# A change to a kernel

A Trainium2 kernel in Tile. Each change is traced through the code before it is run; then its result is given, and at the end why.

## The inputs

From the reference program:

~~~python
D_MODEL = 1024
BATCH = 1
SEQ = 256
DEPTH = 1
D_PLE = 256
M_HEADS = 4
M_QK = 128
M_V = 256
M_WIDTH = M_HEADS * M_V
M_CHUNK = 64
CONV_W = 4
A_HEADS = 8
A_DH = 64
A_WIDTH = A_HEADS * A_DH
IDX_HEADS = 8
IDX_DH = 64
TOPK_MAX = 256
Q_BLOCK = 128
REL_BUCKETS = 32
REL_MAX_DIST = 128
D_MIX = M_WIDTH + A_WIDTH
EPS = 1e-6
PROJ_SIZES = [
    M_HEADS * M_QK,
    M_HEADS * M_QK,
    M_WIDTH,
    M_WIDTH,
    M_WIDTH,
    2 * M_HEADS,
    A_WIDTH,
    A_WIDTH,
    A_WIDTH,
    A_WIDTH,
    IDX_HEADS * IDX_DH,
    IDX_DH,
    IDX_HEADS,
]
PROJ_TOTAL = int(sum(PROJ_SIZES))
SPLIT_POINTS = [int(v) for v in np.cumsum(PROJ_SIZES)[:-1]]
DEPTH_2 = 2
N_MIXERS = 4
GATHER_CHUNK = 16
MAX_POS_OFFSET = 4096
MLA_HEADS = 8
MLA_NOPE = 128
MLA_ROPE = 64
MLA_V = 128
MLA_Q_RANK = 256
MLA_KV_RANK = 256
ROPE_BASE = 10000.0
MOBA_HEADS = 8
MOBA_HD = 128
MOBA_BLOCK = 256
MOBA_TOPK = 3
NSA_HEADS = 8
NSA_GROUPS = 2
NSA_HD = 128
NSA_CMP_LEN = 32
NSA_CMP_STRIDE = 16
def setup_inputs(seed=0):
    out = dict(first_inputs(seed))
    for name, value in second_inputs(seed + 1).items():
        if name != "x":
            out[name + "_2"] = value
    return out
def setup_inputs(seed=0):
    import zlib
    import numpy as np
    out = dict(_drawn_inputs(seed))
    spreads = {}
    factors = {'ffn_conv_b_2': 8.0, 'mla_q_norm_2': 8.0, 'mla_kv_norm_2': 8.0}
    for name, (base, spread) in spreads.items():
        noise = np.random.default_rng([zlib.crc32(name.encode()), seed]).standard_normal(out[name].shape)
        drawn = base * np.exp(spread * noise) if base else spread * noise
        out[name] = __import__('jax').numpy.asarray(drawn.astype(out[name].dtype))
    for name, factor in factors.items():
        out[name] = (out[name] * factor).astype(out[name].dtype)
    return out
~~~

## The kernel

This version passes the check below. Parts that the changes do not touch are left out, as marked.

~~~python
import math
from contextlib import ExitStack, nullcontext
import numpy as np
import concourse.bass as bass
import concourse.tile as tile
from concourse import mybir
F32 = mybir.dt.float32
F32R = mybir.dt.float32r
I32 = mybir.dt.int32
AF = mybir.ActivationFunctionType
ALU = mybir.AluOpType
AX = mybir.AxisListType
PSUM = bass.MemoryType.PSUM
DRAM = bass.MemoryType.DRAM
P = 128
S = 256
D = 1024
KD = D // P
F = 2816
NF = F // P
BIG = 1.0e30
EPS = 1e-6
LN_EPS = 1e-5
ALPHA = 4.0 ** 0.25
N512 = (slice(0, 512), slice(512, 1024))
TAIL = (slice(0, 512), slice(512, 768), slice(768, 1024))
WARM = 15
LATE = 3
NW, NR = 4, 6
PS_BUFS = {"A": 4, "M": 3, "V": 1}
def blk(ap):
    return ap.rearrange("p (b c) -> p b c", b=2)
def rev(ap):
    return blk(ap)[:, :, ::-1]
class G:
    def __init__(self, ctx, tc, a):
        self.tc, self.nc, self.a = tc, tc.nc, a
        pool = lambda n, **kw: ctx.enter_context(tc.tile_pool(name=n, bufs=1, **kw))
        self.cp = pool("cp")
        self.sp = pool("stream")
        self.rp = pool("res")
        self.pp = pool("pp", space=PSUM)
        self.dp = pool("dp", space=DRAM)
        self.modrow = {}
        self.pending, self.marks, self.fed = None, [], {}
        self.queue, self.early, self.have = [], [], set()
        self.ahead = None
    def ps(self, name, tag):
        return self.pp.tile([P, 512], F32, tag=tag, bufs=PS_BUFS[tag], name="ps_" + name)
    def t1(self, name, dt=F32):
        return self.wk.tile([P, S], dt, tag="t1", bufs=18, name=name)
    def t3(self, name, dt=F32):
        return self.wk.tile([P, 3 * P], dt, tag="t3", bufs=8, name=name)
    def b2(self, name, dt=F32):
        return self.wk.tile([P, 512], dt, tag="b2", bufs=8, name=name)
    def b4(self, name):
        return self.wk.tile([P, D], F32, tag="b4", bufs=2, name=name)
    def col(self, n, name):
        return self.rp.tile([P, n], F32, tag=f"col{n}", bufs=16, name=name)
    def xt(self, name):
        return self.rp.tile([P, D], F32, tag="xt", bufs=2, name=name)
    def b4r(self, name):
        return self.wk.tile([P, D], F32, tag="row", bufs=3, name=name)
    def row(self, src, name):
        t = self.b4r("row_" + name)
        self.nc.sync.dma_start(t, src.to_broadcast([P, D]))
        return t
    def quad(self, name, dt=F32R):
        t = self.rp.tile([P, 4, S], dt, tag="xq", bufs=8, name=name)
        return [t[:, k, :] for k in range(4)]
    def xs(self, name):
        h, l = (sum((self.quad(f"{name}{p}{i}") for i in range(2)), []) for p in "hl")
        return list(zip(h, l))
    def bg(self, n=1, tensor=True):
        while self.queue and (n or self.queue[0][1] is None):
            load, mm, add, fin = self.queue.pop(0)
            if mm is None:
                fin()
                continue
            (mm if tensor else add)(self.early.pop(0) if self.early else load())
            n -= 1
    def fetch(self, n):
        while n and self.queue and self.queue[0][1] is None:
            self.queue.pop(0)[3]()
        units = [q for q in self.queue if q[1] is not None]
        for load, *_ in units[len(self.early):n]:
            self.early.append(load())
    def units(self, n):
        for _ in range(n):
            if self.queue and self.queue[0][1] is not None:
                load, mm, *_ = self.queue.pop(0)
                mm(self.early.pop(0) if self.early else load())
    def bg_to(self, i, m):
        while (i, m) not in self.have:
            self.bg()
    def flush(self):
        todo, self.pending = self.pending, None
        if todo is not None:
            todo()
    def after_marks(self, ctx):
        for ins in self.marks:
            ctx.enter_context(self.tc.issue_after(ins.ins))
    def raw(self, name):
        return self.sp.tile([P, 2 * D], F32, tag="raw", bufs=NR, name="raw_" + name)
    def wload(self, w, k0, nk, c0, n, name):
        raw = self.raw(name)
        rv = raw[:, 0:nk * n].rearrange("p (k c) -> p k c", k=nk)
        self.nc.sync.dma_start(rv, w[k0 * P:(k0 + nk) * P, c0:c0 + n].rearrange("(k p) c -> p k c", p=P))
        return rv
    def split(self, src, name, spare=False):
        shape = src.shape[1:]
        n = int(np.prod(shape))
        if spare:
            t = self.sp.tile([P, 2 * D], F32R, tag="raw", bufs=NR, name="ws_" + name)
            hv, lv = t[:, 0:n], t[:, D:D + n]
        else:
            h, l = (self.sp.tile([P, D], F32R, tag=t, bufs=NW, name=f"{t}_{name}") for t in ("wh", "wl"))
# ... lines 118 to 123 left out
    def hilo(self, src, name, to=None):
        h, l = to or (self.t1(name + "h", F32R), self.t1(name + "l", F32R))
        self.nc.scalar.copy(h, src)
        self.last = self.nc.vector.tensor_tensor(l, src, h.bitcast(F32), op=ALU.subtract)
        return h, l
    def mm3(self, ps, wh, wl, xh, xl, start, stop, chk=False):
        T = self.nc.tensor
        T.matmul(ps, wh, xh, start=start, stop=False, skip_group_check=chk)
        T.matmul(ps, wh, xl, start=False, stop=False, skip_group_check=chk)
        T.matmul(ps, wl, xh, start=False, stop=stop, skip_group_check=chk)
    def mm3t(self, ps, xh, xl, wh, wl, start, stop):
        T = self.nc.tensor
        T.matmul(ps, xh, wh, start=start, stop=False)
        T.matmul(ps, xh, wl, start=False, stop=False)
        return T.matmul(ps, xl, wh, start=False, stop=stop)
    def proj(self, w, c0, n, x, name, tag="M", korder=None):
        K = len(x)
# ... lines 141 to 152 left out
    def proj_tok(self, w, c0, n, x, out, name, tick):
        K = len(x)
        for c in range(0, n, 512):
# ... lines 156 to 166 left out
            for tb in range(2):
                self.nc.scalar.copy(out[tb][:, c:c + 512], pst[tb])
    def halves(self, load, ks, x, acc, width, name, ends, done=None, fill=0, by_column=False, pre=None, spare=0):
        ws = {}
        for i, k in enumerate(ks):
# ... lines 172 to 175 left out
        if pre is not None:
            pre()
        self.fetch(fill)
        orders = []
        for tb in range(2):
            cols = list(enumerate(width[tb]))
            late = ks if by_column and tb else ks[-2:]
            orders.append([(k, n, c) for k in ks[:-len(late)] for n, c in cols] + [(k, n, c) for n, c in cols for k in late])
        ins = self.turned = None
        for tb in range(2):
            t = slice(tb * P, (tb + 1) * P)
            first = ins
            for i, (k, n, c) in enumerate(orders[tb]):
                with ExitStack() as ctx:
                    if first is not None and done is not None:
                        ctx.enter_context(self.tc.issue_after(first.ins))
                        if self.turned is not None and not by_column and i >= len(orders[tb]) - LATE:
                            ctx.enter_context(self.tc.issue_after(self.turned.ins))
                    wh, wl = ws[k]
                    ins = self.mm3t(acc(tb, n), x[k][0][:, t], x[k][1][:, t], wh[:, c], wl[:, c], k == ends[0], k == ends[1])
            if tb == 0:
                self.flush()
            if done is not None and tb == 0:
                done(0)
        if fill:
            with self.tc.issue_after(ins.ins):
                self.units(fill)
        if done is not None:
            self.pending = lambda: done(1)
    def tokens(self, w, x, groups, acc, done, name, c0=0, width=None, fill=0, by_column=False, pre=None, load=None, spare=0, each=None):
        width = (N512, TAIL) if by_column else (width or N512,) * 2
        load = load or self.loader(w, c0, width[0][-1].stop, name)
        for ks in groups:
            end = (done, fill, by_column, pre) if ks is groups[-1] else (None, 0, False, None, spare)
            self.halves(load, ks, x, acc, width, name, (groups[0][0], groups[-1][-1]), *end)
            spare = 0
            if each is not None and ks is not groups[-1]:
                each()
    def loader(self, w, c0, n, name):
        got = {}
        def load(k):
            if k not in got:
                k0 = k - k % 2
                rv = self.wload(w, k0, 2, c0, n, f"{name}{k0}")
                got[k0], got[k0 + 1] = rv[:, 0, :], rv[:, 1, :]
            return got[k]
        return load
    def pair(self, name, tag="A", third="M"):
        got = {}
        def acc(tb, n, w=512):
            if (tb, n) not in got:
                got[tb, n] = self.ps(f"{name}{tb}{n}", tag if n < 2 else third)
            return got[tb, n][:, 0:w]
        return acc
    def rsqrt(self, v, name, gain=1.0):
        n = v.shape[-1]
        y = self.col(n, name + "y")
        if gain != 1.0:
            self.nc.vector.tensor_scalar(y, v, 1.0 / (gain * gain), None, op0=ALU.mult)
            v = y
        self.nc.gpsimd.tensor_tensor(y, v, self.mhalf[:, 0:n], op=ALU.pow)
        return y
    def softmax(self, lg, pr, ps, mb, scale, name):
        V = self.nc.vector
        c = self.col(2, "sm" + name)
        V.tensor_tensor_reduce(lg, ps, mb, -scale, 3.0e38, op0=ALU.add, op1=ALU.min, accum_out=c[:, 0:1])
        self.nc.scalar.activation(pr, lg, AF.Exp, bias=c[:, 0:1], scale=-1.0, accum_out=c[:, 1:2])
        r = self.col(1, "smr" + name)
        V.reciprocal(r, c[:, 1:2])
        self.smr = V.tensor_scalar(pr, pr, r, None, op0=ALU.mult)
    def colsum(self, ps, q, src, c, start, stop):
        self.nc.tensor.matmul(ps[32 * q:32 * q + 32, c:c + S], self.ones[:, 0:32], src, start=start, stop=stop,
                              skip_group_check=True, tile_position=(0, 32 * q))
    def transposed(self, src, name, tag="M"):
        out = []
        for q in range(2):
            ps = self.ps(f"{name}{q}", tag)
            for j in range(4):
                k = 4 * q + j
                self.nc.tensor.transpose(ps[:, j * P:(j + 1) * P], src[:, k * P:(k + 1) * P], self.ident)
            out.append(ps)
        return out
    def feed(self, src, tbs, ks, scale, shift, x, name):
        A, V = self.nc.scalar, self.nc.vector
        n = P * len(tbs)
        per = 512 // n
        for i, k in enumerate(ks):
# ... lines 263 to 269 left out
            tt = self.wk.tile([P, S], F32, tag="ft", bufs=2, name=f"{name}f{tbs[0]}{k}")[:, 0:n]
# ... lines 271 to 278 left out
    def mask(self, name, fill, base, cm, step, cmp=ALU.is_ge, pool=None):
        t = (pool or self.cp).tile([P, P], F32, tag=name, name=name)
        self.nc.gpsimd.memset(t, 0.0)
        self.nc.gpsimd.affine_select(t, t, [[step, P]], cmp, fill, base=base, channel_multiplier=cm)
        return t
    def rows(self, parts, name, queue=None):
        t = self.wk.tile([P, P], F32, tag="rows", bufs=3, name="rows" + name)
        n = 0
        for r in parts:
            (queue or self.nc.sync).dma_start(t[n:n + r.shape[0], :], r)
            n += r.shape[0]
        return t, n
    def columns(self, rows, name, tag):
        nc, (t, n) = self.nc, rows
        ps = self.ps("cols" + name, tag)
        nc.tensor.transpose(ps[:, 0:n], t[0:n, :], self.ident[0:n, 0:n])
        c = self.cp.tile([P, n], F32, tag="cols" + name, name="cols" + name)
        nc.vector.tensor_copy(c, ps[:, 0:n])
        return c
def vec(ap, s):
    return ap.rearrange(s, p=P)
def setup_first(g):
    nc, a = g.nc, g.a
    g.ident = g.mask("ident", 1.0, 0, 1, -1, cmp=ALU.not_equal)
    g.mhalf = g.cp.tile([P, 8], F32, tag="mhalf", name="mhalf")
    nc.gpsimd.memset(g.mhalf, -0.5)
    g.ones = g.cp.tile([P, P], F32, tag="ones", name="ones")
    nc.gpsimd.memset(g.ones, 1.0)
def setup_block1(g):
# ... lines 308 to 314 left out
    g.gbias = wk.tile([16, 1], F32, tag="gbias", name="gbias")
# ... lines 316 to 320 left out
    rb = wk.tile([32, 8], F32, tag="rb", name="rb")
    nc.sync.dma_start(oh, a["buckets"])
    nc.sync.dma_start(rb, a["rel_bias"])
    ps = g.ps("relb", "A")
    nc.tensor.matmul(ps[0:8, 0:384], rb, oh, start=True, stop=True)
    row = g.t3("relrow")[0:8]
    nc.vector.tensor_copy(row, ps[0:8, 0:384])
    scr = g.dp.tile([8, 384], F32, tag="relscr", name="relscr")
# ... lines 329 to 334 left out
def setup_block2(g):
    nc, a, cp = g.nc, g.a, g.cp
    V, A = nc.vector, nc.scalar
# ... lines 338 to 351 left out
    g.c = cp.tile([P, KD], F32, tag="c", name="c")
    V.scalar_tensor_tensor(g.c, th, 1.0, cc, op0=ALU.add, op1=ALU.mult)
def rope_tables(g):
    nc, a, cp = g.nc, g.a, g.cp
    V, A, G_ = nc.vector, nc.scalar, nc.gpsimd
# ... lines 357 to 360 left out
    invf = cp.tile([P, 1], F32, tag="invf", name="invf")
    nc.sync.dma_start(invf, a["inv_freq"])
    ang = g.t1("ang")
    V.tensor_scalar(ang, posb, invf, None, op0=ALU.mult)
# ... lines 365 to 368 left out
    for name, turn, add in (("cos", 0.25, math.pi / 2), ("sin", 0.0, 0.0)):
# ... lines 370 to 380 left out
        t = cp.tile([P, S], F32, tag=name, name=name)
        A.activation(t, r, AF.Sin)
        g.trig.append(t)
    g.perm = cp.tile([P, P], F32, tag="perm", name="perm")
# ... lines 385 to 388 left out
    g.cm2 = cp.tile([P, S], F32, tag="cm2", name="cm2")
    G_.memset(g.cm2, 0.0)
    G_.affine_select(g.cm2[:, P:S], g.cm2[:, P:S], [[-1, P]], ALU.is_ge, -BIG, base=0, channel_multiplier=1)
    poc = cp.tile([P, 2], I32, tag="poc", name="poc")
    with nc.allow_non_contiguous_dma("one column of positions"):
        nc.sync.dma_start(poc, a["positions_2"][0].rearrange("(b p) -> p b", p=P))
    pocf = cp.tile([P, 2], F32, tag="pocf", name="pocf")
    g.tc.keep_in_program_order(V.tensor_copy(pocf, poc))
    g.dist = []
    for tb in range(2):
        n = (tb + 1) * P
        d = cp.tile([P, n], F32, tag=f"dist{tb}", name=f"dist{tb}")
# ... lines 401 to 406 left out
def block1(g):
    nc, a = g.nc, g.a
    V, A, T, G_ = nc.vector, nc.scalar, nc.tensor, nc.gpsimd
# ... lines 410 to 413 left out
    with g.tc.manual_schedule():
        for tb in range(2):
# ... lines 416 to 420 left out
        def parts_w(k, n, e):
            c, o = k // 2, slice(512 * (k % 2), 512 * (k % 2 + n))
            if k % 2 == 0 and e == 0:
                ws.append([g.sp.tile([P, D], F32R, tag=t, bufs=NW, name=f"{t}_ixq{c}") for t in ("wh", "wl")])
            hv, lv = (t[:, o] for t in ws[c])
            src = raws[c].rearrange("p k c -> p (k c)")[:, o]
            if e == 0:
                A.copy(hv, src)
            else:
                V.tensor_tensor(lv, src, hv.bitcast(F32), op=ALU.subtract)
# ... lines 431 to 436 left out
        for tb in range(2):
# ... lines 438 to 449 left out
        for _ in range(WARM):
            T.matmul(warm[:, 0:P], g.ident, g.ident, start=True, stop=True)
        g.norm_in = g.columns(norm_in, "n", "M")
        pst = [g.ps(f"xtr{i}", "A") for i in range(4)]
        def trans(k, tb):
            o = (k % 2) * S + tb * P
            T.transpose(pst[k // 2][:, o:o + P], xs[tb][:, k * P:(k + 1) * P], g.ident)
# ... lines 457 to 461 left out
        for k in range(KD):
# ... lines 463 to 473 left out
            for e, f in ((0, 0), (0, 1), (1, 0)):
                for i in range(4):
                    o = pix[i // 2][:, (i % 2) * S:(i % 2 + 1) * S]
                    c = 512 * (k % 2) + P * i
                    T.matmul(o, ws[k // 2][e][:, c:c + P], u[k][f], start=k == 0 and (e, f) == (0, 0) and i % 2 == 0,
                             stop=k == KD - 1 and (e, f) == (1, 0), skip_group_check=True)
        for i in range(4):
            V.tensor_copy(rev(ixq[i]), blk(pix[i // 2][:, (i % 2) * S:(i % 2 + 1) * S]))
# ... lines 482 to 501 left out
    mv = [g.b4(f"mv{tb}") for tb in range(2)]
    done = {}
    ha0, nums = [], []
    def side():
        ps = g.ps("grow", "A")
        T.matmul(ps[0:4, 0:S], g.ident[0:16, 8:12], g16, start=True, stop=True)
        T.matmul(ps[0:4, S:2 * S], g.ident[0:16, 12:16], g16, start=True, stop=True)
        for tb in range(2):
            psw = g.ps(f"iwt{tb}", "A")
# ... lines 511 to 517 left out
        V.tensor_tensor(r2, r2, fr, op=ALU.min)
        A.activation(r2, r2, AF.Exp)
        A.activation(r2, r2, AF.Ln, bias=1.0)
        V.tensor_scalar(r1, fr, 0.0, None, op0=ALU.min)
        V.tensor_tensor(r1, r1, r2, op=ALU.subtract)
        V.tensor_tensor_scan(Bc, r1, g.zero4, 0.0, op0=ALU.add, op1=ALU.add)
        V.tensor_tensor(ar, li, Bc, op=ALU.subtract)
        V.tensor_tensor_scan(Mx, ar, ar, 0.0, op0=ALU.max, op1=ALU.max)
        V.tensor_tensor(bm, Bc, Mx, op=ALU.add)
        mscr = g.dp.tile([4, S], F32, tag="mscr", name="mscr")
# ... lines 528 to 532 left out
        for tb in range(2):
            n = (tb + 1) * P
            sc = g.t1(f"sc{tb}")
            for h in range(8):
                ps = g.ps(f"sc{tb}_{h}", "A")
                T.matmul(ps[:, 0:n], ixq[h // 2][:, tb * P:(tb + 1) * P], ik[h % 2][:, 0:n], start=True, stop=True)
                r = g.t1(f"scr{tb}_{h}")
                A.activation(r[:, 0:n], ps[:, 0:n], AF.Relu)
# ... lines 541 to 550 left out
        for tb in range(2):
            T.transpose(ps[:, tb * 8:tb * 8 + 4], ar[:, tb * P:(tb + 1) * P], g.ident[0:4, 0:4])
            T.transpose(ps[:, tb * 8 + 4:tb * 8 + 8], bm[:, tb * P:(tb + 1) * P], g.ident[0:4, 0:4])
        gcol = g.wk.tile([P, 2, 8], F32, tag="gcol", name="gcol")
        V.tensor_copy(gcol, ps[:, 0:16].rearrange("p (b c) -> p b c", b=2))
        en = g.wk.tile([P, 2, 4], F32, tag="en", name="en")
# ... lines 557 to 568 left out
        for tb in range(2):
# ... lines 570 to 573 left out
            neg.append(ng)
        while "av" not in done:
            yield
        prs, pts = {}, {}
        for st in range(10):
            h = st
            if h < 8:
# ... lines 581 to 583 left out
                for tb in (0, 1):
                    n, off = (tb + 1) * P, tb * P
                    T.matmul(ps[:, off:off + n], aq[h // 2][lo:lo + 64, tb * P:n], ak[h // 2][lo:lo + 64, 0:n], start=True, stop=True)
                for tb in (0, 1):
                    n, off = (tb + 1) * P, tb * P
# ... lines 589 to 600 left out
            if 0 <= h < 8:
                lo = 64 * (h % 2)
                hav = g.ps(f"hav{h}", "A")
                c = slice(P * (h // 2), P * (h // 2 + 1))
                T.matmul(hav[:, 0:S], av[0][:, c], pts[h][:, 0:S], start=True, stop=False, skip_group_check=True)
                T.matmul(hav[:, P:S], av[1][:, c], pts[h][:, S:S + P], start=False, stop=True, skip_group_check=True)
                if h % 2 == 0:
                    ha0.append(g.t1(f"ha0{h // 2}"))
                A.copy(ha0[-1][lo:lo + 64, :], hav[lo:lo + 64, 0:S])
            yield
        while "mv" not in done:
            yield
        pws, sqs = [], []
        for st in range(5):
            h = st
            if h < 4:
                q, k = mqk[h], mqk[4 + h]
                pss = g.ps(f"ms{h}", "A")
                T.matmul(pss[:, 0:S], k[:, 0:P], q, start=True, stop=True)
                T.matmul(pss[:, S:S + P], k[:, P:S], q[:, P:S], start=True, stop=True)
                wt = g.t3(f"wt{h}")
                G_.affine_select(wt[:, 0:S], mb_[:, h, :], [[1, S]], ALU.is_ge, BIG, base=0, channel_multiplier=-1)
# ... lines 623 to 629 left out
            if h >= 0:
                pw = pws[h]
                psn = g.ps(f"mn{h}", "A")
                for vv in range(2):
                    c = 256 * h + 128 * vv
                    T.matmul(psn[:, vv * S:(vv + 1) * S], mv[0][:, c:c + P], pw[:, 0:S], start=True, stop=False, skip_group_check=True)
                    T.matmul(psn[:, vv * S + P:(vv + 1) * S], mv[1][:, c:c + P], pw[:, S:S + P], start=False, stop=True, skip_group_check=True)
                sq, nm = g.b2(f"msq{h}"), g.b2(f"mnum{h}")
                A.activation(sq, psn, AF.Square)
# ... lines 639 to 645 left out
        for h in range(4):
            g.colsum(pd, h, pws[h][:, 0:S], 0, True, False)
        for h in range(4):
            T.matmul(pd[32 * h:32 * h + 32, P:S], g.ones[:, 0:32], pws[h][:, S:S + P], start=False, stop=True, skip_group_check=True,
                     tile_position=(0, 32 * h))
        for e in range(2):
# ... lines 652 to 661 left out
        den, var = (g.wk.tile([P, 2, 4], F32, tag=n, name=n) for n in ("den", "mvar"))
        V.tensor_scalar(den, stc[:, 0], -1.0, None, op0=ALU.mult)
        V.tensor_tensor(den, stc[:, 0], den, op=ALU.max)
        V.tensor_tensor(den, den, en, op=ALU.max)
        V.scalar_tensor_tensor(den, den, EPS, den, op0=ALU.mult, op1=ALU.mult)
# ... lines 667 to 671 left out
        for tb in range(2):
# ... lines 673 to 676 left out
        for h in range(4):
            pb = g.ps(f"mrb{h}", "A")
            T.matmul(pb[:, 0:S], g.ident[0:4, h:h + 1].to_broadcast([4, P]), rrow, start=True, stop=True)
            for vv in range(2):
                t = nums[h][:, vv * S:(vv + 1) * S]
# ... lines 682 to 684 left out
    iw = g.wk.tile([P, 2, 8], F32, tag="iw", name="iw")
    steps = side()
    n_tick = [0]
    def tick():
        next(steps, None)
        n_tick[0] += 1
        if n_tick[0] >= 16 and n_tick[0] % 2 == 0 and (0, 2) not in g.have:
            g.bg(tensor=n_tick[0] < 24)
# ... lines 693 to 701 left out
    g.proj_tok(w, 5128, 512, u, av, "av", tick)
    done["av"] = 1
    cw = g.conv_w
    mqk = g.quad("mq", F32) + g.quad("mk", F32)
# ... lines 706 to 714 left out
        V.scalar_tensor_tensor(mqk[i], th, 1.0, y, op0=ALU.add, op1=ALU.mult)
        tick()
    g.proj_tok(w, 1024, 1024, u, mv, "mv", tick)
    done["mv"] = 1
    mix = [None] * 12
    for i, ps in g.proj(w, 5640, 4, u, "az"):
        th, z = g.t1(f"azt{i}"), g.t1(f"azs{i}")
        A.activation(th, ps, AF.Tanh, scale=0.5)
        V.scalar_tensor_tensor(z, th, 1.0, ps, op0=ALU.add, op1=ALU.mult)
        V.scalar_tensor_tensor(z, ha0[i], 0.5, z, op0=ALU.mult, op1=ALU.mult)
# ... lines 725 to 737 left out
        V.scalar_tensor_tensor(th, th, 1.0, ps, op0=ALU.add, op1=ALU.mult)
        V.scalar_tensor_tensor(th, to[i], 1.0, th, op0=ALU.add, op1=ALU.mult)
# ... lines 740 to 746 left out
        for tb in range(2):
# ... lines 748 to 751 left out
    def pdone(tb):
        for n, c in enumerate(N512):
            A.copy(pw[tb][:, c], pacc(tb, n))
    g.tokens(a["w_ple"][0], pT, [[0, 1]], pacc, pdone, "pw")
    g.flush()
    rope_tables(g)
    hl = g.xs("hl")
    wacc = g.pair("wo")
    def hdone(tb):
        for n, c in enumerate(N512):
            V.tensor_tensor(xt[tb][:, c], xt[tb][:, c], wacc(tb, n), op=ALU.add)
        pst = g.transposed(xt[tb], f"hT{tb}")
        t = slice(tb * P, (tb + 1) * P)
        for k in range(KD):
            o = pst[k // 4][:, (k % 4) * P:(k % 4 + 1) * P]
            A.copy(hl[k][0][:, t], o)
            V.tensor_tensor(hl[k][1][:, t], o, hl[k][0][:, t].bitcast(F32), op=ALU.subtract)
    g.tokens(a["w_out"][0], mix, [[8, 9], [10, 11], [0, 1], [2, 3], [4, 5, 6, 7]], wacc, hdone, "wo",
             each=lambda: g.bg(tensor=False))
    return xt, hl, pw
def gated(g, xt, hl, pw):
    nc, a = g.nc, g.a
    V, A = nc.vector, nc.scalar
# ... lines 775 to 778 left out
    aff = affine(g, "af0", g.norm_final, None, g.mod[0][1], g.mod[0][0])
    def done(tb):
        h, ss = xt[tb], g.col(2, f"fss{tb}")
        for n, c in enumerate(N512):
            th = g.b2(f"pgt{tb}{n}")
            A.activation(th, gacc(tb, n), AF.Tanh, scale=0.5)
            V.scalar_tensor_tensor(th, th, 1.0, pw[tb][:, c], op0=ALU.add, op1=ALU.mult)
            V.scalar_tensor_tensor(h[:, c], th, 0.5, h[:, c], op0=ALU.mult, op1=ALU.add)
            ia = A.activation(th, h[:, c], AF.Square, accum_out=ss[:, n:n + 1])
        v = g.col(1, f"fnv{tb}")
        V.tensor_scalar(v, ss[:, 0:1], ss[:, 1:2], D * EPS, op0=ALU.add, op1=ALU.add)
        r = g.rsqrt(v, f"fnr{tb}", 32.0)
        iv = V.tensor_scalar(h[:, 0:512], h[:, 0:512], r, None, op0=ALU.mult)
        if tb == 0:
            g.marks = [ia, iv]
        A.mul(h[:, 512:1024], h[:, 512:1024], r)
        out.emit(g, h, tb, aff)
    g.tokens(a["w_ple_gate"][0], hl, [[0, 1], [2, 3, 4, 5, 6, 7]], gacc, done, "pg")
    out.rows = nf, None
    return out
def modulation(g):
    nc, a = g.nc, g.a
    V, T = nc.vector, nc.tensor
    g.mod = [[None] * 6, [None] * 6]
    for i in range(2):
        for m in (1, 0, 2, 4, 3, 5):
            def load(k, i=i, m=m):
                return g.wload(a["mod_w_2"][i], k, 2, D * m, D, f"mod{i}{m}{k}")
            st = {"ps": None, "acc": None, "tensor": 0}
            def quads(st, lhs, v, stop, i=i, m=m):
                start = st["ps"] is None
                if start:
                    st["ps"] = g.ps(f"mod{i}{m}", "V")[:, 0:S]
                for j in range(4):
                    T.matmul(st["ps"][32 * j:32 * j + 32, :], lhs, v[:, S * j:S * j + S], start=start, stop=stop,
                             skip_group_check=True, tile_position=(0, 32 * j))
            def mm(rv, k, st=st, quads=quads):
                for e in range(2):
                    st["tensor"] += 1
                    quads(st, g.c[:, k + e:k + e + 1].to_broadcast([P, 32]), rv[:, e], st["tensor"] == KD)
            def add(rv, k, st=st, i=i, m=m):
                for e in range(2):
                    c = g.c[:, k + e:k + e + 1]
                    if st["acc"] is None:
                        st["acc"] = g.rp.tile([P, D], F32, tag="modacc", bufs=1, name=f"modacc{i}{m}")
                        nc.scalar.mul(st["acc"], rv[:, e], c)
                    else:
                        nc.vector.scalar_tensor_tensor(st["acc"], rv[:, e], c, st["acc"], op0=ALU.mult, op1=ALU.add)
            def fin(i=i, m=m, st=st, quads=quads):
                if st["acc"] is not None:
                    quads(st, g.ones[:, 0:32], st["acc"], True)
                t, mb = (g.rp.tile([P, S], F32, tag=n, name=f"{n}{i}{m}") for n in ("modr", "modb"))
                src = g.a["mod_b_2"]
# ... lines 832 to 835 left out
                pt = g.ps(f"modt{i}{m}", "V")
                for b in range(2):
                    T.transpose(pt[:, b * P:(b + 1) * P], t[:, b * P:(b + 1) * P], g.ident)
                c = g.cp.tile([P, KD], F32, tag=f"mod{i}{m}", name=f"mod{i}{m}")
                V.tensor_copy(c.rearrange("p (j b) -> p b j", b=2), pt[:, 0:S].rearrange("p (b j r) -> p b j r", b=2, j=4)[:, :, :, 0])
                g.mod[i][m] = c
                if m in (2, 5):
                    scr = g.dp.tile([1, D], F32, tag=f"modscr{i}{m}", name=f"modscr{i}{m}")
# ... lines 844 to 846 left out
            for k in range(0, KD, 2):
                g.queue.append((lambda k=k, f=load: f(k), lambda rv, k=k, f=mm: f(rv, k), lambda rv, k=k, f=add: f(rv, k), None))
            g.queue.append((None, None, None, fin))
def affine(g, name, gain, shift, scale, offset):
    V = g.nc.vector
    s1, b1 = g.col(8, name + "s"), g.col(8, name + "b")
    V.scalar_tensor_tensor(s1, scale, 1.0, gain, op0=ALU.add, op1=ALU.mult)
    if shift is None:
        V.tensor_copy(b1, offset)
    else:
        V.scalar_tensor_tensor(b1, scale, 1.0, shift, op0=ALU.add, op1=ALU.mult)
        V.tensor_tensor(b1, b1, offset, op=ALU.add)
    return s1, b1
class Norm:
    def __init__(self, g, name):
        self.g, self.name = g, name
        self.x = g.xs(name)
        self.r = [None, None]
    def emit(self, g, xh, tb, aff):
        self.r[tb] = xh
        lo, hi = list(range(4)), list(range(4, KD))
        todo = [((1,), lo), ((0,), hi), ((1,), hi)] if tb else [((0,), lo)]
        for tbs, ks in todo:
            g.feed(self.r, tbs, ks, *aff, self.x, self.name)
    def residual(self):
        def step(t, row, op):
            def run(ins):
                with self.g.tc.issue_after(ins.ins):
                    self.g.nc.vector.tensor_tensor(t, t, row, op=op)
            return run
        gain, shift = self.rows
        todo = []
        for tb in range(2):
# ... lines 880 to 883 left out
def residual_moments(g, name, z, acc, cols, scale, after):
    V = g.nc.vector
# ... lines 886 to 896 left out
def rstd(g, name, var):
    v = g.col(1, f"{name}v")
    g.nc.vector.tensor_scalar(v, var, LN_EPS, None, op0=ALU.add)
    return g.rsqrt(v, f"{name}r")
def resid_ln(g, i, j, prev, nxt, name):
    nc, a = g.nc, g.a
    V, A = nc.vector, nc.scalar
    scale = g.row(g.modrow[i, (2, 5)[j]], name + "m")
    gain, shift = (g.row(a[n][i, j:j + 1, :], name + n) for n in ("ln_g_2", "ln_b_2"))
    out = Norm(g, name)
    aff = affine(g, name + "a", g.ln_g[:, i, j, :], g.ln_b[:, i, j, :], *nxt)
    def done(tb, acc):
        z, h = prev[tb], f"{name}{tb}"
        cols = TAIL if tb and j == 0 else N512
        after = g.marks if tb else ()
        mean, var = residual_moments(g, h, z, lambda n: acc(tb, n), cols, scale, after)
        r = rstd(g, h, var)
        nr = g.col(1, f"{h}nr")
        iv = V.scalar_tensor_tensor(nr, mean, -1.0, r, op0=ALU.mult, op1=ALU.mult)
        V.tensor_scalar(z[:, 0:512], z[:, 0:512], mean, r, op0=ALU.subtract, op1=ALU.mult)
        A.activation(z[:, 512:1024], z[:, 512:1024], AF.Identity, bias=nr, scale=r)
        if tb == 0:
            g.marks = [iv]
        out.emit(g, z, tb, aff)
    out.rows = gain, shift
    return out, done
def last_ln(g, prev):
    nc, a = g.nc, g.a
    V, A = nc.vector, nc.scalar
    scale = g.row(g.modrow[1, 5], "endm")
    gain, shift = (g.row(a[n][1, 1:2, :], "end" + n) for n in ("ln_g_2", "ln_b_2"))
    marks = []
    def done(tb, acc):
        z, h = prev[tb], f"end{tb}"
        cols = TAIL if tb else N512
        mean, var = residual_moments(g, h, z, lambda n: acc(tb, n), cols, scale, marks)
        r = rstd(g, h, var)
        if tb:
            for c in cols:
                V.scalar_tensor_tensor(z[:, c], z[:, c], mean, gain[:, c], op0=ALU.subtract, op1=ALU.mult)
        else:
            nr = g.col(1, f"{h}nr")
            marks.append(V.scalar_tensor_tensor(nr, mean, -1.0, r, op0=ALU.mult, op1=ALU.mult))
        for c in cols:
            o = z[:, c]
            if tb:
                V.scalar_tensor_tensor(o, o, r, shift[:, c], op0=ALU.mult, op1=ALU.add)
            else:
                A.activation(o, o, AF.Identity, bias=nr, scale=r)
                nc.gpsimd.tensor_tensor(o, o, gain[:, c], op=ALU.mult)
                nc.gpsimd.tensor_tensor(o, o, shift[:, c], op=ALU.add)
            (nc.sync if tb else nc.scalar).dma_start(g.out[0, tb * P:(tb + 1) * P, c], o)
    return done
def heads(g, name, logits, bias, scale, vtok, tag, fill, n=8):
    T, A = g.nc.tensor, g.nc.scalar
    prs, pts, out = {}, {}, g.xs(name + "o")
    for st in range(n + 2):
        h = st
        if h < n:
            ps = g.ps(f"{name}lg{h}", "A")
            lg, prs[h] = g.t3(f"{name}ls{h}"), g.t3(f"{name}pr{h}")
            for tb in (0, 1):
                logits(h, ps[:, tb * P:tb * P + (tb + 1) * P], tb)
            for tb in (0, 1):
                s = slice(tb * P, tb * P + (tb + 1) * P)
                g.softmax(lg[:, s], prs[h][:, s], ps[:, s], bias[tb], scale(h), f"{name}{h}{tb}")
        fill(st)
        h = st - 1
        if 0 <= h < n:
            pst = g.ps(f"{name}pt{h}", "A")
            for e in range(3):
                T.transpose(pst[:, e * P:(e + 1) * P], prs[h][:, e * P:(e + 1) * P], g.ident)
            pts[h] = g.t3(f"{name}pT{h}")
            A.copy(pts[h], pst[:, 0:3 * P])
        h = st - 2
        if 0 <= h < n:
            po = g.ps(f"{name}o{h}", tag)
            c = slice(h * P, (h + 1) * P)
            T.matmul(po[:, 0:S], vtok[0][:, c], pts[h][:, 0:S], start=True, stop=False, skip_group_check=True)
            T.matmul(po[:, P:S], vtok[1][:, c], pts[h][:, S:S + P], start=False, stop=True, skip_group_check=True)
            g.hilo(po[:, 0:S], f"{name}o{h}", out[h])
    return out
def mla(g, x, ln, early):
    nc, a = g.nc, g.a
    V, A, T = nc.vector, nc.scalar, nc.tensor
    w = a["mla_w_in_2"][0]
    cuts = [slice(0, 256), slice(256, 576)]
    lacc = g.pair("lat")
    cq, ck = [[(g.t1(f"{n}h{k}", F32R), g.t1(f"{n}l{k}", F32R)) for k in range(2)] for n in ("cq", "ck")]
    kx = g.t1("krx")
    def done(tb):
        pk, pq = lacc(tb, 1, 320), lacc(tb, 0, 256)
        ss = g.col(2, f"lss{tb}")
        junk = g.b2(f"lsq{tb}")
        A.activation(junk[:, 0:S], pk[:, 0:S], AF.Square, accum_out=ss[:, 0:1])
        ia = A.activation(junk[:, S:2 * S], pq, AF.Square, accum_out=ss[:, 1:2])
        V.tensor_scalar(ss, ss, 256.0 * EPS, None, op0=ALU.add)
        r = g.rsqrt(ss, f"lr{tb}", 16.0)
        lt = g.b4(f"lt{tb}")[:, 0:640]
        V.tensor_scalar(lt[:, 0:S], pk[:, 0:S], r[:, 0:1], None, op0=ALU.mult)
        iv = V.tensor_scalar(lt[:, S:2 * S], pq, r[:, 1:2], 192.0 ** -0.5, op0=ALU.mult, op1=ALU.mult)
        if tb == 0:
            g.marks = [ia, iv]
        for e in range(2):
            A.copy(lt[:, 512 + 64 * e:576 + 64 * e], pk[:, S:320])
        p1, p2 = g.ps(f"ltT{tb}", "M"), g.ps(f"ltR{tb}", "M")
        t = slice(tb * P, (tb + 1) * P)
        for e in range(5):
            T.transpose((p1[:, e * P:(e + 1) * P] if e < 4 else p2[:, 0:P]), lt[:, e * P:(e + 1) * P], g.ident)
        for e, (h_, l_) in enumerate(ck + cq):
            w_ = g.lat_norm[:, (2 + e) % 4:(2 + e) % 4 + 1]
            o = p1[:, e * P:(e + 1) * P]
            A.mul(h_[:, t], o, w_)
            V.scalar_tensor_tensor(l_[:, t], o, w_, h_[:, t].bitcast(F32), op0=ALU.mult, op1=ALU.subtract)
        A.copy(kx[:, t], p2[:, 0:P])
    def loads(hf):
        rv = g.wload(a["mla_w_ukv_2"][0], 0, 2, 1024 * hf, 1024, f"ukv{hf}")
        raw = g.raw(f"uq{hf}")[:, 0:2 * 768].rearrange("p (k c) -> p k c", k=2)
        for k in range(2):
            src = a["mla_w_uq_2"][0][k * P:(k + 1) * P, 768 * hf:768 * hf + 768].rearrange("p (h c) -> p h c", h=4)
            nc.sync.dma_start(raw[:, k, 0:512].rearrange("p (h c) -> p h c", h=4), src[:, :, 0:P])
            nc.sync.dma_start(raw[:, k, 512:768].rearrange("p (h c) -> p h c", h=4), src[:, :, P:192])
        return rv, raw
    acc = lambda tb, n: lacc(tb, n, (256, 320)[n])
    first = []
    g.tokens(w, x, [[0, 1, 2, 3], [4, 5, 6, 7]], acc, done, "lat", width=cuts, fill=4, pre=lambda: first.append(loads(0)))
    g.flush()
    rest = early()
    def rope(src, name):
        ps = g.ps(name + "rp", "A")
        T.matmul(ps[:, 0:S], g.perm, src, start=True, stop=True)
        t, u = g.t1(name + "rc"), g.t1(name + "rs")
        nc.gpsimd.tensor_tensor(t, src, g.trig[0], op=ALU.mult)
        V.tensor_tensor(u, ps[:, 0:S], g.trig[1], op=ALU.mult)
        nc.gpsimd.tensor_tensor(t, t, u, op=ALU.add)
        return t
    krr = rope(kx, "kr")
    kr = [g.t1(f"krz{e}") for e in range(2)]
    for e in range(2):
        o = 64 * (1 - e)
        nc.gpsimd.memset(kr[e][o:o + 64, :], 0.0)
        A.copy(kr[e][64 * e:64 * e + 64, :], krr[64 * e:64 * e + 64, :])
    vt = [g.b4(f"mlav{tb}") for tb in range(2)]
    qr = [None] * 4
    kn, qn = g.quad("kn0", F32) + g.quad("kn1", F32), g.quad("qn0", F32) + g.quad("qn1", F32)
    def units(hf):
        rv, raw = first.pop() if first else loads(hf)
        with ExitStack() as ctx:
            if hf == 0:
                g.after_marks(ctx)
            ws = [g.split(rv[:, k, :], f"ukv{hf}{k}") for k in range(2)]
        wv = [[t.rearrange("p (h c) -> p h c", h=4) for t in w_] for w_ in ws]
        pv = [g.ps(f"mlv{hf}{tb}", "M") for tb in range(2)]
        for tb in range(2):
            for k in range(2):
                t = slice(tb * P, (tb + 1) * P)
                o = pv[tb].rearrange("p (h c) -> p h c", h=4)
                g.mm3t(o, ck[k][0][:, t], ck[k][1][:, t], wv[k][0][:, :, P:S], wv[k][1][:, :, P:S], k == 0, k == 1)
            A.copy(vt[tb][:, 512 * hf:512 * hf + 512], pv[tb])
            yield
        for hh in range(4):
            h = 4 * hf + hh
            ps = g.ps(f"kn{h}", "M")
            for k in range(2):
                g.mm3(ps[:, 0:S], wv[k][0][:, hh, 0:P], wv[k][1][:, hh, 0:P], *ck[k], k == 0, k == 1)
            A.copy(kn[h], ps[:, 0:S])
            yield
        with ExitStack() as ctx:
            if hf == 0:
                g.after_marks(ctx)
            wq = [g.split(raw[:, k, :], f"uq{hf}{k}") for k in range(2)]
        for pr in range(2):
            ps = g.ps(f"qr{hf}{pr}", "M")
            for k in range(2):
                h_, l_ = (t[:, 512 + P * pr:512 + P * pr + P] for t in wq[k])
                g.mm3(ps[:, 0:S], h_, l_, *cq[k], k == 0, k == 1)
            xq = g.t1(f"qrx{hf}{pr}")
            V.tensor_copy(xq, ps[:, 0:S])
            yield
            qr[2 * hf + pr] = rope(xq, f"qr{hf}{pr}")
            for e in range(2):
                hh = 2 * pr + e
                h = 4 * hf + hh
                ps = g.ps(f"qn{h}", "M")
                for k in range(2):
                    h_, l_ = (t[:, hh * P:hh * P + P] for t in wq[k])
                    g.mm3(ps[:, 0:S], h_, l_, *cq[k], k == 0, k == 1)
                ins = V.tensor_copy(qn[h], ps[:, 0:S])
                if hf and rest:
                    rest.pop(0)(ins)
                yield
    for _ in units(0):
        pass
    later = units(1)
    def fill(st):
        for _ in range(4):
            next(later, None)
        if (0, 3) not in g.have:
            g.bg(0 if g.queue[0][1] is None else 1)
    def logits(h, out, tb):
        n = (tb + 1) * P
        T.matmul(out, qn[h][:, tb * P:n], kn[h][:, 0:n], start=True, stop=False)
        T.matmul(out, qr[h // 2][:, tb * P:n], kr[h % 2][:, 0:n], start=False, stop=True)
    o = heads(g, "mla", logits, (g.cm2[:, P:S], g.cm2), lambda h: 1.0, vt, "M", fill)
    n, done = ln()
    acc = g.pair("mlay")
    part = lambda tb, n: acc(tb, n, (N512, TAIL)[tb][n].stop - (N512, TAIL)[tb][n].start)
    g.tokens(a["mla_w_o_2"][0], o, [[0, 1], [2, 3], [4, 5, 6, 7]], part, lambda tb: done(tb, part), "mlay", fill=4, by_column=True)
    return n
def moba(g, x, ln, early):
    nc, a = g.nc, g.a
    A, T, V = nc.scalar, nc.tensor, nc.vector
    w = a["moba_w_in_2"][0]
    vacc = g.pair("mobav")
    load = g.ahead or g.loader(w, 2048, D, "mobav")
    vt = [g.b4(f"mobav{tb}") for tb in range(2)]
    def vdone(tb):
        for n, c in enumerate(N512):
            A.copy(vt[tb][:, c], vacc(tb, n))
    g.tokens(w, x, [[0, 1, 2, 3], [4, 5], [6, 7]], vacc, vdone, "mobav", c0=2048, load=load)
    g.flush()
    rest = early()
    q, k = [], []
    def units():
        for hp in range(4):
            for m, ps in g.proj(w, 256 * hp, 2, x, f"mobaq{hp}"):
                q.append(g.t1(f"mobaq{2 * hp + m}"))
                A.mul(q[-1], ps, 128.0 ** -0.5 * 2.0 ** (2 * hp + m + 1))
                yield
            for m, ps in g.proj(w, 1024 + 256 * hp, 2, x, f"mobak{hp}"):
                k.append(g.t1(f"mobak{2 * hp + m}"))
                A.copy(k[-1], ps)
                yield
    proj = units()
    for _ in range(5):
        next(proj)
    def fill(st):
        for _ in range(2):
            next(proj, None)
        if st >= 1 and rest:
            rest.pop(0)(g.smr)
        if st and (1, 3) not in g.have:
            g.bg(0 if g.queue[0][1] is None else 1, tensor=False)
    def logits(h, out, tb):
        n = (tb + 1) * P
        T.matmul(out, q[h][:, tb * P:n], k[h][:, 0:n], start=True, stop=True)
    o = heads(g, "moba", logits, g.dist, lambda h: 2.0 ** -(h + 1), vt, "V", fill)
    n, done = ln()
    acc = g.pair("mobay")
    part = lambda tb, n: acc(tb, n, (N512, TAIL)[tb][n].stop - (N512, TAIL)[tb][n].start)
    g.tokens(a["moba_w_o_2"][0], o, [[0, 1], [2, 3], [4, 5, 6, 7]], part, lambda tb: done(tb, part), "mobay", fill=4, by_column=True)
    return n
def ffn(g, i, x, ln, early):
    nc, a = g.nc, g.a
    V, A, T = nc.vector, nc.scalar, nc.tensor
    w, wo = a["ffn_w_in_2"][i], a["ffn_w_out_2"][i]
    cw, cb = g.ffc[i], g.ffb[i]
    hid = [None] * NF
    def gate(n, pa):
        s = g.t1(f"fs{i}_{n}")
        A.activation(s, pa, AF.Identity, bias=cb[:, n:n + 1], scale=cw[:, 2, n:n + 1])
        V.scalar_tensor_tensor(s[:, 1:S], pa[:, 0:S - 1], cw[:, 1, n:n + 1], s[:, 1:S], op0=ALU.mult, op1=ALU.add)
        V.scalar_tensor_tensor(s[:, 2:S], pa[:, 0:S - 2], cw[:, 0, n:n + 1], s[:, 2:S], op0=ALU.mult, op1=ALU.add)
        A.activation(s, s, AF.Gelu_apprx_tanh)
        return s
    def hidden(n, e, pb):
        V.tensor_tensor(e, e, pb, op=ALU.mult)
        hid[n] = g.hilo(e, f"fo{i}_{n}", hid[n])
    facc = g.pair(f"fi{i}")
    ft = [g.b4(f"fi{i}t{tb}") for tb in range(2)]
    got = {}
    def fload(k):
        k2 = k - k % 2
        if k2 not in got:
            got[k2] = g.raw(f"fi{i}_{k2}").rearrange("p (k e c) -> p k e c", k=2, e=2)
            for e in range(2):
                nc.sync.dma_start(got[k2][:, :, e, :], w[k2 * P:(k2 + 2) * P, e * F:e * F + 512].rearrange("(k p) c -> p k c", p=P))
        return got[k2][:, k % 2].rearrange("p e c -> p (e c)")
    def fdone(tb):
        for n, c in enumerate(N512):
            A.copy(ft[tb][:, c], facc(tb, n))
    g.tokens(None, x, [[0, 1, 2, 3], [4, 5, 6, 7]], facc, fdone, f"fi{i}_", load=fload, spare=2)
    g.flush()
    hid[0:8] = g.xs(f"fh{i}")
    hid[8:12] = [[g.t3(f"fh{i}{n}{p}", F32R)[:, 0:S] for p in "hl"] for n in range(4)]
    hid[12:15] = [[t[:, 0:S], t[:, S:2 * S]] for t in (g.b2(f"fh{i}{n}", F32R) for n in range(3))]
    for n in range(4):
        ps = g.ps(f"fit{i}{n}", "A")
        for e in range(2):
            for tb in range(2):
                c = 512 * e + n * P
                T.transpose(ps[:, e * S + tb * P:e * S + (tb + 1) * P], ft[tb][:, c:c + P], g.ident)
        hidden(n, gate(n, ps[:, 0:S]), ps[:, S:2 * S])
    rest = early()
    todo = [0, 2]
    last = NF - (6, 8)[i]
    acc = g.pair(f"fy{i}", third="V")
    width = N512, TAIL if i else N512
    part = lambda tb, n: acc(tb, n, width[tb][n].stop - width[tb][n].start)
    load = g.loader(wo, 0, D, f"fo{i}_")
    ends = 0, NF - 1
    for c in range(4, NF, 2):
        ra = g.wload(w, 0, KD, c * P, 2 * P, f"fa{i}_{c}")
        rb = g.wload(w, 0, KD, F + c * P, 2 * P, f"fb{i}_{c}")
        gs = []
        for e, rv in enumerate((ra, rb)):
            ps = g.ps(f"f{i}{e}_{c}", "M")
            for j in range(2):
                wh, wl = g.split(rv[:, :, j * P:(j + 1) * P], f"f{i}{e}_{c + j}")
                for k in range(KD):
                    g.mm3(ps[:, j * S:(j + 1) * S], wh[:, k], wl[:, k], *x[k], k == 0, k == KD - 1)
            for j in range(2):
                o = ps[:, j * S:(j + 1) * S]
                hidden(c + j, gs[j], o) if e else gs.append(gate(c + j, o))
        todo.append(c)
        if c >= 6 and rest:
            rest.pop(0)(g.last)
        g.bg(1 if i else 2, tensor=False)
        if c == NF - 4:
            n, done = ln()
        while todo[0] < min(c, last):
            m = todo[0]
            ks = [k for k in (m, m + 1) if k < last]
            g.halves(load, ks, hid, part, width, f"fo{i}_", ends)
            todo = todo[1:]
    def pre():
        if i == 0:
            g.ahead = g.loader(a["moba_w_in_2"][0], 2048, D, "mobav")
            g.ahead(0), g.ahead(2)
    g.halves(load, list(range(last, NF)), hid, part, width, f"fo{i}_", ends, lambda tb: done(tb, part), 0 if i else 2, i == 1, pre)
    return n
def program(tc, a, out):
    with ExitStack() as ctx:
        g = G(ctx, tc, a)
        g.out = out
        g.wk = ctx.enter_context(tc.tile_pool(name="wk", bufs=1))
        h, hl, pw = block1(g)
        n = gated(g, h, hl, pw)
        for i in range(2):
            def mid(i=i, n=n):
                g.bg_to(i, 3)
                return resid_ln(g, i, 0, n.r, (g.mod[i][4], g.mod[i][3]), f"ln{i}0")
            n = (mla, moba)[i](g, n.x, mid, n.residual)
            def end(i=i, n=n):
                g.bg_to(i, 5)
                if i == 0:
                    g.bg_to(1, 0)
                    return resid_ln(g, 0, 1, n.r, (g.mod[1][1], g.mod[1][0]), "ln01")
                return None, last_ln(g, n.r)
            n = ffn(g, i, n.x, end, n.residual)
        g.flush()
_INS = ["x", "p", "w_in", "b_gate", "conv_w", "w_out", "norm_in", "m_norm", "rel_bias", "w_ple", "w_ple_gate", "norm_final",
        "c_2", "positions_2", "mod_w_2", "mod_b_2", "ln_g_2", "ln_b_2", "ffn_w_in_2", "ffn_conv_w_2", "ffn_conv_b_2",
        "ffn_w_out_2", "mla_w_in_2", "mla_q_norm_2", "mla_w_uq_2", "mla_kv_norm_2", "mla_w_ukv_2", "mla_w_o_2",
        "moba_w_in_2", "moba_w_o_2"]
def constants():
    d = np.maximum(255 - np.arange(384), 0)
    large = 16 + (np.log(np.maximum(d, 1).astype(np.float32) / np.float32(16)) / np.float32(math.log(8.0))
                  * np.float32(16)).astype(np.int32)
    b = np.where(d < 16, d, np.minimum(large, 31))
    f = np.power(np.float32(10000.0), -(np.arange(32, dtype=np.float32) / np.float32(32)))
    return {"buckets": (np.arange(32)[:, None] == b[None, :]).astype(np.float32),
            "inv_freq": np.tile(f, 4).reshape(P, 1).astype(np.float32)}
def kernel(**inputs):
    import concourse.bacc as bacc
    from concourse.bass_utils import run_bass_kernel_spmd
    nc = bacc.Bacc("TRN2", target_bir_lowering=False, num_devices=1)
    arrays = {f"in_{n}_dram": np.ascontiguousarray(inputs[n]) for n in _INS}
    arrays.update({f"in_{n}_dram": v for n, v in constants().items()})
    a = {n[3:-5]: nc.dram_tensor(n, v.shape, mybir.dt.from_np(v.dtype), kind="ExternalInput").ap() for n, v in arrays.items()}
    out = nc.dram_tensor("out_0_dram", (1, S, D), F32, kind="ExternalOutput").ap()
    with tile.TileContext(nc, schedule_with_timeline_sim=True) as tc:
        program(tc, a, out)
    r = run_bass_kernel_spmd(nc, [arrays], core_ids=[0])
    return r.results[0]["out_0_dram"]
~~~

## The check

Each version is built for the chip and then run in the instruction-level simulator with its race detector on. The run must end, and the outputs must be finite and agree with the reference within bounds. A version can fail by a data race, a semaphore race, a deadlock, NaN or inf, wrong values, a read of memory that it has not written, or a refusal by the build. The simulator fills memory that was never written with NaN and refuses most reads of bytes that still belong to an earlier tile. Tile gives a tile its slot at its first write; tiles of one tag take their slots in the order in which the code first writes them, while other ready work may be reordered; a deadlock over slots is found when the kernel is built.

## Change 1, to the kernel above

~~~diff
--- before.py
+++ after.py
@@ -1144,7 +1144,7 @@
     n, done = ln()
     acc = g.pair("mobay")
     part = lambda tb, n: acc(tb, n, (N512, TAIL)[tb][n].stop - (N512, TAIL)[tb][n].start)
-    g.tokens(a["moba_w_o_2"][0], o, [[0, 1], [2, 3], [4, 5, 6, 7]], part, lambda tb: done(tb, part), "mobay", fill=4, by_column=True)
+    g.tokens(a["moba_w_o_2"][0], o, [[0, 1], [2, 3], [4, 5, 6, 7]], part, lambda tb: done(tb, part), "mobay", by_column=True)
     return n
 def ffn(g, i, x, ln, early):
     nc, a = g.nc, g.a
~~~

### Trace

1. The diff has one hunk, in `moba`: the last `g.tokens(...)` call, for `moba_w_o_2`, drops `fill=4` and so takes the default `fill=0`. Nothing else is edited. Indirectly affected are `g.queue`, `g.early`, the "raw" slots of four modulation loads, the tag "modacc", and the PSUM tag "V", which has one slot (`PS_BUFS = {"A": 4, "M": 3, "V": 1}`).

2. What `fill` did: `tokens` passes it to `halves` for the last group only. `halves` runs `self.fetch(fill)` and, after the matmuls, `if fill: ... self.units(fill)`. With 4, up to four queue units had their loads issued and their `mm` run. With 0, `fetch(0)` fails its `while n` test and the slice `units[len(self.early):0]` is empty, so nothing is popped. `early` stays consistent.

3. Which units are these? `modulation` queues m in the order 1, 0, 2, 4, 3, 5 for each i, four units plus one `fin` per m. Assume (0,5)'s `fin` heads the queue when `ffn` 0 starts, after mla's `fill=4`. The loop `range(4, NF, 2)` has 9 trips of `g.bg(2, tensor=False)`, giving 18 units: (1,1), (1,0), (1,2), (1,4), and two of (1,3). The final `halves` with fill 2 takes the other two. In `moba`, `fill(st)` at st = 1 sees `queue[0][1] is None` and calls `bg(0)`, which runs the `fin` of (1,3) and stops at the first unit of (1,5). Even if the count differed, the guard `(1, 3) not in g.have` and `bg_to(1, 3)` bring the queue to (1,5). The line that adds to `have` is left out of `fin`; `bg_to` could not end without it.

4. Before the change, the four units of (1,5) ran as matmuls inside `moba`, opening the "V" tile `mod15`. At `ffn` 1, c = 4, `g.bg(1, ...)` met the `fin`, which used `mod15` and then `modt15`, both ahead of any "V" tile of `ffn` 1 in code order.

5. After the change, in `ffn` with i = 1:
 - c = 4: `bg(1, tensor=False)` loads unit 0 and runs `add`; `st["acc"]` becomes the "modacc" tile, written by `nc.scalar.mul`. No PSUM is used.
 - c = 6 and 8: units 1 and 2 by `add`.
 - c = 10: unit 3; then n is 0 but `self.queue[0][1] is None`, so `fin` runs in the same call.
 `fin` sees `st["acc"] is not None` and calls `quads(st, g.ones[:, 0:32], st["acc"], True)`; `st["ps"]` is None, so it takes `g.ps("mod15", "V")`. Later it takes `modt15`, also "V".

6. Is "V" free at c = 10? `acc = g.pair(f"fy{i}", third="V")`, and `width = N512, TAIL if i else N512`. For i = 1, tb = 1 has three columns, so `acc(1, 2)` is a "V" tile. At c = 4, after `g.bg`, todo is [0, 2, 4] and `while todo[0] < min(c, last)` with last = 14 runs `halves` for m = 0 and m = 2. The tb = 1 pass writes `fy112` with k = 0, `start` true. So `fy112` takes the only "V" slot first, before `mod15` in code order.

7. When is `fy112` released? Its accumulation ends at k = `ends[1]` = 21, in the final `halves` over `range(14, 22)`. It is then read by `done(1)` through `residual_moments(g, h, z, lambda n: acc(tb, n), cols, ...)`, which also receives `scale`. The body of that function is left out, but any read of the finished `fy112` must follow k = 21.

8. Does that release need `fin`? In `last_ln`, `scale = g.row(g.modrow[1, 5], "endm")`, called at c = 18 after `g.bg_to(i, 5)`. The modrow entry comes from `fin`'s m = 5 branch through `modscr15`, whose lines are partly left out. The source row `t` in `fin` is made from the `quads` sum in `mod15`. So the evacuation of `fy112` needs `scale`, `scale` needs `mod15`, and `mod15` needs the slot of `fy112`. The slot rule also fixes `fy112` ahead of `mod15`, so reordering does not open the cycle.

9. Could ffn 0 show the same pattern harmlessly? There tb = 1 uses `N512`, two columns on "A"; no column of `acc` holds "V" when its `fin`s run. That difference explains why the add path works there and not here.

10. Other places: "modacc" has one slot, last used by (1,3), whose `fin` ran in `moba`; it is free. Four loads in `ffn` 1 use "raw" with 6 slots, in the manner of ffn 0's two per trip. `ScalarE` and `VectorE` operands there are SBUF, legal.

11. Weighing: the "V" slot cycle holds on every schedule, and slot deadlocks are found at build, ahead of any value comparison. The forecast is a deadlock between `fy112` and `mod15`.

Verdict before the run: it deadlocks (chance of passing: 4 in 100).

### Result

The version deadlocked.

~~~text
DeadlockException: Deadlock detected!
Tile ps_mod15_8717 (needed by I-8718, InstMatmult from kernel.py::813) is waiting for a slot of tag 'V' of pool 'pp' (bufs=1); all of that tag's slots are held by ps_fy112_8173.
If the tiles on a line above must be live at the same time, raise bufs= for their tag or give some of them another tag.
  line 1268, in kernel: with tile.TileContext(nc, schedule_with_timeline_sim=True) as tc:
~~~

## Trying a fix

Steps 6 to 8 found it: `ps_mod15_8717`, needed by I-8718 at kernel.py::813, waits for the only slot of tag 'V' (bufs=1), held by `ps_fy112_8173`. All four units and the `fin` of (1,5) must run before `ffn` 1's first `g.halves`.

~~~diff
--- before.py
+++ after.py
@@ -1212,5 +1212,5 @@
         if c >= 6 and rest:
             rest.pop(0)(g.last)
-        g.bg(1 if i else 2, tensor=False)
+        g.bg(4 if i else 2, tensor=False)
         if c == NF - 4:
             n, done = ln()
~~~

At c = 4 `bg(4, tensor=False)` adds four units into "modacc", then runs `fin`, so `mod15` and `modt15` pass through "V" before `fy112`, where the passing kernel also ran that `fin`. Later calls find an empty queue. New are four "raw" loads in one trip over six slots, but each is consumed by its `add` before the next in code order. Remaining risk is a race or left-out lines; it looks small. Chance of passing: 92 in 100.

The patched version passed the check.

The run confirms that the patched version builds and passes the check; it was not run on a chip. The patch cures the fault and keeps `fill=4` out of the `moba_w_o_2` call. It gives up spreading four `add` units over trips c = 4 to 10. "must run before" is too strong: that holds only while `third="V"` shares the slot, and the `g.halves` meant is the first one in the loop over `c`, since the earlier `g.tokens` call also runs `halves` but takes no "V" tile. Raising `fill`'s guard in `moba` to `(1, 5)` is another place, untested.

## Why change 1 failed

The deciding rule is the check's: Tile gives a slot at first write, and tiles of one tag are first written in code order. With one "V" slot, a tile whose release needs a result of a later "V" tile can never be released.

Before the change, the four units of (1,5) ran as matmuls in `moba`, and the first `g.bg` of `ffn` 1 ran their `fin` ahead of the first `g.halves` of the loop over `c`.

On a chip. The build stops while the instructions are being ordered, so no program exists and nothing reaches a chip.

The trace in hindsight. Steps 5 to 8 decided it and hold: `fin` lands at c = 10, after the third-column accumulator took the slot at c = 4. Step 3 assumed the queue position on entering `ffn` 0, and rightly added that the guard and `bg_to(1, 3)` in `moba` make up for a shorter count. The message settles holder and waiter. That the accumulator's evacuation needs `modrow[1, 5]` rests partly on left-out lines of `fin` and `residual_moments`. The pass of the patched version agrees with it but does not test that route alone.

To carry over. When a change defers queued background work, trace where each step that takes a slot now falls, and check whether all slots of the tag it needs are already held by tiles whose release depends on that same work.
